# A change to a kernel

A Trainium2 kernel in raw Bass. Each change is traced through the code before it is run; then its result is given, and at the end why.

## The inputs

From the reference program:

~~~python
D_MODEL = 1024
BATCH = 1
SEQ = 256
DEPTH = 2
CTX_LEN = 256
GRID_W = 64
N_HEADS = 16
HEAD_DIM = D_MODEL // N_HEADS
D_FF = 2816
N_MIXERS = 2
NA_KH_MAX = 8
NA_KW = 16
NA_QC = 16
NA_KBW = 2 * NA_KW
CONV_W = 3
ROPE_BASE = 10000.0
N_MOD = 9
N_NA_LAYERS = (DEPTH + N_MIXERS - 1) // N_MIXERS
N_CONV_LAYERS = DEPTH // N_MIXERS
DN_ALPHA = (2.0 * DEPTH) ** 0.25
DN_BETA = (8.0 * DEPTH) ** -0.25
LN_EPS = 1e-6
N_META = 16
CHUNK = 128
PAD = CHUNK
ROPE_THETA = 10000.0
EPS = 1e-6
LB_FLOOR = 1e-30
RET_HEADS = 4
RET_DK = 128
RET_DV = 256
HG_HEADS = 8
HG_DK = 128
HG_DV = 128
DA_HEADS = 8
DA_DH = 64
DA_DV = 2 * DA_DH
N_BRANCH = 3
BRANCH_WIDTH = 1024
Q_BLOCK = 128
MASK_VALUE = -1e30
RET_QK_W = RET_HEADS * RET_DK
RET_V_W = RET_HEADS * RET_DV
HG_K_W = HG_HEADS * HG_DK
HG_V_W = HG_HEADS * HG_DV
DA_QK_W = DA_HEADS * 2 * DA_DH
DA_V_W = DA_HEADS * DA_DV
IN_WIDTH = sum(IN_SPLITS)
F32 = jnp.float32
_drawn_inputs = setup_inputs
def setup_inputs(seed=0):
    out = dict(first_inputs(seed))
    for name, value in second_inputs(seed + 1).items():
        if name != "x":
            out[name + "_2"] = value
    return out
def setup_inputs(seed=0):
    import zlib
    import numpy as np
    out = dict(_drawn_inputs(seed))
    spreads = {}
    factors = {'na_rpb': 26.951,
     'hg_lb_2': 13.119,
     'da_subln_g_2': 4.827,
     'norm_ffn_g_2': 2.842,
     'ffn_conv_b_2': 5.51,
     'norm_final_g_2': 8.114}
    for name, (base, spread) in spreads.items():
        noise = np.random.default_rng([zlib.crc32(name.encode()), seed]).standard_normal(out[name].shape)
        drawn = base * np.exp(spread * noise) if base else spread * noise
        out[name] = jnp.asarray(drawn.astype(out[name].dtype))
    for name, factor in factors.items():
        out[name] = (out[name] * factor).astype(out[name].dtype)
    return out
~~~

## The kernel

This version passes the check below. Parts that the changes do not touch are left out, as marked.

~~~python
from contextlib import ExitStack
import math
import numpy as np
import concourse.bass as bass
from concourse import mybir
F32 = mybir.dt.float32
F32R = mybir.dt.float32r
I32 = mybir.dt.int32
ALU = mybir.AluOpType
ACT = mybir.ActivationFunctionType
AX = mybir.AxisListType
P = 128
D = 1024
KT = D // P
F = 2816
FT = F // P
SEQ = 256
CTX = 256
N_META = 16
T1 = SEQ + CTX
T2 = N_META + SEQ
DEPTH = 2
PW = 512
UW = 256
NSLOT = 4
SHALLOW = ((0, 4), (4, 4))
DEEP = ((0, 4), (4, 4), (8, 4), (12, 4), (16, 3), (19, 3))
ADA = DEPTH * 9 * D // PW
# ... lines 29 to 35 stand in the diff
HH = 8
DH = 8
ALPHA = (2.0 * DEPTH) ** 0.25
EPS = 1e-6
IN_W = 13312
TURN = 4
# ... lines 42 to 44 left out
COLS = {}
_at = 0
for _name, _n in (("c", 2 * KT), ("ada_b", DEPTH * 9 * KT), ("ln_g", DEPTH * 3 * KT), ("ln_b", DEPTH * 3 * KT),
                  ("mix_g", DEPTH * KT), ("ffn_g", DEPTH * KT), ("final_g", KT), ("sc_w", 3 * KT),
                  ("conv_w", DEPTH * 3 * 2 * FT), ("conv_b", DEPTH * 2 * FT), ("hg_lb", DEPTH * KT),
                  ("subln", DEPTH), ("lam", DEPTH * 4)):
    COLS[_name] = _at
    _at += _n
NCOL = _at
# ... lines 54 to 90 left out
    for key, dim in (("_r", 128), ("_d", 64)):
# ... lines 92 to 116 left out
def gemm_steps(w):
    steps = []
    def add(name, units, src, layer=0, t0=0, T=SEQ, kch=SHALLOW, unroll=False):
        steps.append(dict(name=name, units=units, src=src, layer=layer, t0=t0, T=T, kch=kch, unroll=unroll))
    def plain(ap, col0=0):
        v = ap.rearrange("(k p) n -> p k n", p=P)
        def src(u, k0, nk):
# ... lines 124 to 127 left out
    def paired(ap, first, second):
        v = ap.rearrange("(k p) n -> p k n", p=P)
        def src(u, k0, nk):
# ... lines 131 to 155 left out
    for layer in range(DEPTH):
        w_in = w["w_in_2"][layer]
        for n, kinds in enumerate(((("store", 4, 0, 0), ("store", 4, 1024, 8), ("gate", 4, 2048, 16)),
# ... lines 159 to 161 left out
            for kind, units, at, tile in kinds:
# ... lines 163 to 168 left out
                steps[-1]["rope"] = {0: {1: (0, 1), 2: (2, 3), 3: (4, 5)}, 1024: {0: (6, 7)},
                                     7168: {u: (2 * u - 2, 2 * u - 1) for u in range(1, 8)}}.get(at, {})
                steps[-1]["values"] = {2048: 0, 6144: 1, 7168: 2}.get(at)
# ... lines 172 to 179 left out
        add("conv", FT, paired(w["w_ffn_in_2"][layer], 0, F), layer, t0=needed(layer), T=T2)
# ... lines 181 to 183 left out
    U, S = 0, 0
    for s in steps:
        s["U0"], s["S0"] = U, S
        U += s["units"]
# ... lines 188 to 199 stand in the diff
    ctx = ExitStack()
    with ctx:
        def sem(name):
            return ctx.enter_context(nc.semaphore(name))
        base = 16512
        arena = nc.sbuf_usable_end - 64
        class Region:
            def __init__(self, at):
                self.at = at
            def take(self, name, shape, dt=F32):
                off = (self.at + 31) // 32 * 32
                size = 4 * int(np.prod(shape[1:]))
                self.at = off + size
                assert self.at <= arena, (name, self.at, arena)
                return nc.alloc_sbuf_tensor_at(name, shape, dt, offset=off)
        R = Region(base)
        raw = R.take("raw", [P, NSLOT, 4, UW])
        high = R.take("high", [P, NSLOT, 4, UW], F32R)
        low = R.take("low", [P, NSLOT, 4, UW], F32R)
        x_at = R.at
        X = R.take("X", [P, KT, T1])
        cols = R.take("cols", [P, NCOL])
# ... lines 222 to 226 left out
        rs_at = (R.at + 31) // 32 * 32
        RS = R.take("RS", [P, 2, T1])
        epsc = R.take("epsc", [P, 2])
        dst = R.take("dst", [P, 4, 4])
        common_end = R.at
        A = Region(common_end)
        XX = A.take("XX", [P, 2, KT, T1], F32R)
        XH, XL = XX[:, 0, :, :], XX[:, 1, :, :]
        xl_at = A.at - 4 * KT * T1
        ACC = Region(xl_at).take("ACC", [P, T1])
        inner = A.at
        GG = A.take("GG", [P, 2, FT, T1], F32R)
        GH, GL = GG[:, 0, :, :], GG[:, 1, :, :]
        GU = Region(inner).take("GU", [P, 4, T1])
        A2 = Region(inner)
        TC = A2.take("TC", [P, KT, T1])
        TQ = A2.take("TQ", [P, KT, T1])
        E1 = Region(A.at)
        e1_at = (A.at + 31) // 32 * 32
        SG = E1.take("SG", [P, 2, T1])
# ... lines 247 to 263 stand in the diff
        NV = A4.take("NV", [P, 4, D])
        NVT = A4.take("NVT", [P, KT, T1])
        TBZ = A4.take("TBZ", [P, NH * 6 * GRID_W + CTX])
        TB = TBZ[:, 0:NH * 6 * GRID_W].rearrange("p (h j c) -> p h j c", j=6, c=GRID_W)
        NT = Region(A4.at - 4 * (NH * 6 * GRID_W + CTX) - 4 * KT * T1)
        SB = NT.take("SB", [P, 4, T1])
        PT = NT.take("PT", [P, 4, T1])
        SB2 = Region(e1_at).take("SB2", [P, 2, T1])
        nst = A4.take("nst", [P, 6, 4])
        A5 = Region(inner + 2 * 4 * FT * T1 // 2)
        UP = A5.take("UP", [P, KT, SEQ + 2])
        CV = A5.take("CV", [P, KT, SEQ])
        A5.at = max(A5.at, e1_end)
        con2 = Region(arena // 32 * 32 - 4 * NC2 - 32).take("con2", [P, NC2])
        B = Region(common_end)
        H = B.take("H", [P, KT, T2])
        NHh = B.take("NHh", [P, KT, T2], F32R)
        nhl_at = B.at
        NHl = B.take("NHl", [P, KT, T2], F32R)
        SQ = Region(nhl_at).take("SQ", [P, KT, T2])
        b_inner = B.at
        Y = B.take("Y", [P, KT, T2])
        oh_at = B.at
        OH = B.take("OH", [P, KT, T2], F32R)
# ... lines 288 to 291 left out
        MI = B.take("MI", [P, 24, T2])
        MJ = B.take("MJ", [P, 8, T2])
        MG = B.take("MG", [P, 8, T2])
        assert B.at <= arena - 4 * NC2 - 96
        QB = Region(oh_at).take("QB", [P, KT, T2])
        QB1 = Region(x_at).take("QB1", [P, KT, T2])
        DEC = Region(x_at).take("DEC", [P, 3 * RH, T2])
        GR1 = Region(x_at + 4 * KT * T2).take("GR1", [P, 6, T2])
        GR2 = Region(con1_at + 4 * P).take("GR2", [P, 2, T2])
        GR = Region(x_at).take("GR", [P, KT, T2])
        AM = Region(ol_at).take("AM", [P, KT, T2])
        B2 = Region(b_inner)
        G2H = B2.take("G2H", [P, FT, T2], F32R)
        G2L = B2.take("G2L", [P, FT, T2], F32R)
        CB = B2.take("CB", [P, 4, T2])
        SG2 = B2.take("SG2", [P, 4, T2])
        assert B2.at <= arena - 4 * NC2 - 96
        TN = Region(b_inner).take("TN", [P, KT, T2])
        PS = ctx.enter_context(nc.psum_tensor("PS", [P, 8, PW], F32))
# ... lines 311 to 315 left out
        s_raw = [sem(f"raw_slot{q}_loaded") for q in range(NSLOT)]
        s_part = [sem(f"ada_slot{q}_loaded") for q in range(len(parts_at))]
        s_raw0 = [sem(f"raw_first_panel{n}_loaded") for n in range(ADA_FIRST)]
        s_high = sem("high_chunks")
# ... lines 320 to 325 stand in the diff
        s_added = sem("high_products_added")
        s_gb = sem("conv_hidden_ready")
        s_hh = sem("hidden_high")
        s_hl = sem("hidden_low")
        s_adarow = sem("ada_row_ready")
# ... lines 331 to 333 left out
        s_adacols = sem("ada_columns_turned")
# ... lines 335 to 350 left out
        s_res = sem("residual_ready")
        s_chain = sem("dve_chain")
# ... lines 353 to 372 left out
        def ahead(s, i, p):
            nch = len(s["kch"])
            for c in range(nch):
                S = s["S0"] + 2 * nch * i + nch * p + c + NSLOT
                nk = s["kch"][c + NSLOT][1] if c + NSLOT < nch else 4
                yield S, slot_of(s, p, c), nk, not isinstance(S, int) or S < n_chunks
        def behind(eng, s, split, epilogue, second=None, between=None, after=None, ahead_of=None):
            def two(i, first=False):
                for p in range(2):
# ... lines 382 to 386 left out
                    if first and not p and between:
# ... lines 388 to 397 left out
            if not s.get("begun"):
# ... lines 399 to 405 left out
        def unit_of(S):
            s = next(s for s in reversed(steps) if s["S0"] <= S)
            return s["U0"] + (S - s["S0"]) // len(s["kch"])
        def previous(A):
            return next((B for B in range(A - 1, -1, -1) if part_slot[B] == part_slot[A]), None)
# ... lines 411 to 421 stand in the diff
        def flat(ap):
            return ap.rearrange("p a t -> p (a t)")
        def bc(ap, n):
            return bass.AP(ap.tensor, ap.offset, [ap.ap[0], [0, n], *ap.ap[1:]])
# ... lines 426 to 435 left out
        SUM_BANK, VAR_BANK, COL_BANK, ROW_BANK = 4, 5, 5, 6
        def bank(p, j, n=1):
            return PS[:, 2 * p + j:2 * p + j + n, :]
        def ones_pair(b, src, T, v):
            for k in (2 * v, 2 * v + 1):
                last = nc.tensor.matmul(PS[:, b, 0:T], ones[:], src[:, k, 0:T], start=(k == 0), stop=(k == KT - 1))
# ... lines 442 to 563 left out
        def tail_logs(act, layer, n, half):
# ... lines 565 to 572 left out
            src = PS[:, 2 + 2 * half:4 + 2 * half, :].rearrange("p b (h t) -> p (b h) t", h=2)
# ... lines 574 to 598 left out
        def values_pe(pe, s, n):
            t0, wd = CHUNKS[n]
            src = (MI[:, 8:16, :], MJ, MI[:, 16:24, :])[s["values"]]
# ... lines 602 to 615 left out
        def rope_pe(pe, s, tiles, freed):
            first = rope_first(s)
            rot = cc("rot_d" if s["at"] == 7168 else "rot_r", P)
            pe.wait_ge(s_free, freed)
            for u in tiles:
                if first + u >= 2:
                    pe.wait_ge(s_rope1, first + u - 1)
                nc.tensor.matmul(PS[:, 6 + u % 2, 0:T2], rot, MI[:, u, :], start=True, stop=True).then_inc(s_rot, 1)
        def rope_dve(dve, s, tiles):
            first = rope_first(s)
            sin = cc("sin_d" if s["at"] == 7168 else "sin_r")
            for u in tiles:
                dve.wait_ge(s_rot, first + u + 1)
                if u >= 2:
                    dve.wait_ge(s_rope2, first + u - 1)
                nc.vector.tensor_tensor(EX[:, u % 2, :], PS[:, 6 + u % 2, 0:T2], sin,
                                        ALU.mult).then_inc(s_rope1, 1)
            for u in tiles:
                dve.wait_ge(s_rope1, first + u + 1)
                dve.wait_ge(s_ropec, first + u + 1)
                nc.vector.tensor_tensor(MI[:, u, :], MI[:, u, :], EX[:, u % 2, :], ALU.add).then_inc(s_rope2, 1)
        def rope_pool(pool, s, n):
            first = rope_first(s)
            cos = cc("cos_d" if s["at"] == 7168 else "cos_r")
            for u in range(n):
                pool.wait_ge(s_rot, first + u + 1)
# ... lines 642 to 836 left out
        def da_act(act, layer, early_split, early_gate):
# ... lines 838 to 846 left out
            for t in range(DU + 7):
# ... lines 848 to 876 left out
                if t in DA_FILLS:
                    x = DA_FILLS.index(t)
                    if x % 2:
                        act.wait_ge(s_chunk, merge_step(layer, 2)["S0"] + x + 5)
# ... lines 881 to 1194 left out
        def hg_dve(dve, link, layer, early_split, early_gate):
# ... lines 1196 to 1210 left out
            def pick_level(n, c):
# ... lines 1212 to 1214 left out
                parts = [(c * P, P, PS[:, level_banks(n, c):level_banks(n, c) + 2, :])]
# ... lines 1216 to 1218 left out
                for t0, wd, src in parts:
                    src = src.rearrange("p a (h t) -> p (a h) t", t=wd)
# ... lines 1221 to 1297 left out
        def na_values_act(act, h):
            n, a = divmod(h, 2)
            act.wait_ge(s_nvt, h + 1)
            nc.scalar.copy(NV[:, n, a * PW:(a + 1) * PW], PS[:, SUM_BANK, :]).then_inc(s_nvc, 1)
# ... lines 1302 to 1319 left out
        def na_pe(pe, U_end):
# ... lines 1321 to 1325 left out
            for j in range(NU // 2 + 3):
                if j == 1:
                    pe.wait_ge(s_nvc, KT)
                    pe.wait_ge(s_mod, ADA // TURN)
# ... lines 1330 to 1459 left out
        def rms_act(act, m):
# ... lines 1461 to 1464 left out
            nc.scalar.activation(RS[:, 1, 0:T2], RS[:, 0, 0:T2], ACT.Exp, scale=-0.5).then_inc(s_rrd, 1)
# ... lines 1466 to 1469 left out
        def rms_dve(dve, m, name, layer):
# ... lines 1471 to 1476 left out
            for k in range(KT):
                out = s_rmod if m < 4 else s_modd_final
                nc.vector.scalar_tensor_tensor(TN[:, k, :], H[:, k, :], col(name, layer * KT + k),
                                               RS[:, 1, 0:T2], ALU.mult, ALU.mult).then_inc(out, 1)
# ... lines 1481 to 1486 left out
        def _(sp):
            def ada_src(n, c):
                layer, i = divmod(n, ADA // DEPTH)
                v = w["ada_w"][layer].rearrange("(k p) n -> p k n", p=P)
                return [v[:, 2 * c + x, PW * i:PW * i + PW] for x in range(2)]
            def load(dst, loaded, parts):
                for src, ks, ns in parts:
                    sp.dma_start(dst[:, ks, ns], src).then_inc(loaded, 16)
            def load_ada(dst, loaded, n, c):
                for x, src in enumerate(ada_src(n, c)):
                    d = dst[:, 2 * x:2 * x + 2, :].rearrange("p a n -> p (a n)")
                    sp.dma_start(d, src).then_inc(loaded, 16)
# ... lines 1499 to 1510 stand in the diff
                for c, (k0, nk) in enumerate(s["kch"]):
                    S, slot = S0 + c, slot_of(s, p, c)
                    if not isinstance(S, int) or S >= NSLOT:
                        sp.wait_ge(s_low, S + 1)
                    if not isinstance(S, int) or S:
                        load(raw[:, slot], s_raw[slot], s["src"](u, k0, nk))
                    for A in issued_after(S):
                        load_part(A)
            for n in (0, 2, 1, 3):
                if n == 1:
                    load(raw[:, 0], s_raw[0], steps[0]["src"](0, *SHALLOW[0]))
                for c in range(4):
                    load_ada(raw0[:, 4 * FIRST_PLACE[n] + c], s_raw0[n], n, c)
            for s in steps:
                nch = len(s["kch"])
                if rolled(s):
                    with sp.Fori(0, s["units"] // 2) as i:
                        for p in range(2):
                            load_unit(s, 2 * i + p, p, s["S0"] + nch * (2 * i + p))
                else:
                    for u in range(s["units"]):
                        load_unit(s, u, u % 2, s["S0"] + nch * u)
            sp.wait_ge(s_modd_final, KT)
            sp.dma_start(out_d, TN[:, :, N_META:T2]).then_inc(s_out, 16)
            sp.wait_ge(s_out, 16)
        @block.tensor
        def _(pe):
            for _ in range(4):
                pe.sem_inc(s_chunk, 1)
            norms = rmss = 0
            def ada_part(n, c):
                t, x = divmod(n, TURN)
                if n < ADA_FIRST:
                    src = raw0[:, 4 * FIRST_PLACE[n] + c]
                    if c == 0:
                        pe.wait_ge(s_raw0[n], 128)
                    rows, first, final = ROW_BANK + n % 2, n < 2, n >= 2
                else:
                    A = 4 * (n - ADA_FIRST) + c
                    src = parts_at[part_slot[A]]
                    pe.wait_ge(s_part[part_slot[A]], 32 * part_slot[:A + 1].count(part_slot[A]))
                    if x == 0 and c == 0:
                        pe.wait_ge(s_adarow, max(1, t - 1))
                    rows, first, final = ROW_BANK + t % 2, x == 0, x == TURN - 1
                for y in range(2):
                    k = 2 * c + y
                    h, g = divmod(k, 4)
                    last = nc.tensor.matmul(PS[32 * g:32 * g + 32, rows, :],
                                            SCW[:, k, SC0 - 2 * x:SC0 - 2 * x + 32],
# ... lines 1560 to 1565 stand in the diff
                    pe.wait_ge(s_mod, t)
                else:
                    pe.wait_ge(s_mod0, 1)
                if pairs_done[0]:
                    pe.wait_ge(s_nr1, pairs_done[0])
                turns_done[0] = t + 1
                ada_fold().then_inc(s_adacols, 1)
            def ada_fold():
                for j in range(4):
                    last = nc.tensor.matmul(PS[:, COL_BANK, 2 * TURN * j:2 * TURN * (j + 1)],
                                            adarow[:, j * P:(j + 1) * P], con1[:, C1["fold"]:C1["fold"] + 2 * TURN],
# ... lines 1577 to 1579 left out
            for n in (0, 2, 1, 3):
# ... lines 1581 to 1584 left out
                for c in range(4):
                    ada_part(n, c)
            def early_chunk(s, x):
                u, c = divmod(x, 2)
                S, b = s["S0"] + x, early_bank(s["n"], u)
                pe.wait_ge(s_low, S + 5)
# ... lines 1591 to 1602 left out
                last.then_inc(s_chunk, 1)
            def early_piece(s, i):
# ... lines 1605 to 1607 left out
                pe.wait_ge(s_low, s["S0"] + x + 5)
# ... lines 1609 to 1617 left out
                if j:
                    last.then_inc(s_chunk, 1)
                elif c:
                    last.then_inc(s_filled, 1)
            for n_step, s in enumerate(steps):
# ... lines 1623 to 1635 left out
                def rows_ready(u, c, k_end):
# ... lines 1637 to 1640 left out
                    if len(s["kch"]) > 2:
                        pe.wait_ge(s_hl, s["hid0"] + 2 - FT + k_end)
                    if name == "add" and len(s["kch"]) == 2:
                        pe.wait_ge(s_yl, 2 * s["layer"] + c + 1)
                    if name == "res" and s["r"] == 1 and s["layer"]:
                        pe.wait_ge(s_hl, s["hid0"] + 2 * c)
                def gemm_unit(u, p, S, slot0):
                    kch = s["kch"]
                    for c, (k0, nk) in enumerate(kch):
                        pe.wait_ge(s_low, S + c + 5)
# ... lines 1651 to 1655 left out
                        slot = (slot0 + c) % NSLOT
                        for j in range(2):
                            if isinstance(S, int) and S + c == 0 and j == 1:
                                ada_columns(0)
                            out = bank(p, j)[:, :, t0:T].rearrange("p a n -> p (a n)")
                            for k in range(nk):
                                if name in ("glu", "v", "cgate") and (rolled(s) or not u) and j == 0:
                                    pe.wait_ge(s_xl, KT * norms + k0 + k + 1)
                                if s.get("after_rms") and (rolled(s) or not u) and j == 0 and k % 2 == 0:
                                    pe.wait_ge(s_rxl, 4 * (rmss - 1) + (k0 + k) // 2 + 1)
                                wh = high[:, slot, k, j * P:(j + 1) * P]
                                wl = low[:, slot, k, j * P:(j + 1) * P]
                                xh, xl = mh[:, k0 + k, t0:T], ml[:, k0 + k, t0:T]
                                begin, end = k0 + k == 0, c == len(kch) - 1 and k == nk - 1
                                if wide(s, u):
                                    two = bank(p, j).rearrange("p a (x n) -> p (a x) n", x=2)
                                    both = (XX if mh is XH else GG)[:, :, k0 + k, 0:T]
# ... lines 1673 to 1677 left out
                                        last = nc.tensor.matmul(two, wh, both, start=False, stop=end)
                                    continue
                                nc.tensor.matmul(out, wh, xh, start=begin, stop=False)
                                nc.tensor.matmul(out, wh, xl, start=False, stop=False)
# ... lines 1682 to 1688 stand in the diff
                            na_values_pe(pe, s["halves"][u])
                def sum_pair(v):
                    pe.wait_ge(s_acc, 5 * (norms + 1))
                    nc.tensor.matmul(PS[:, SUM_BANK, 0:T], ones[:], row_acc(T), start=True, stop=False)
# ... lines 1693 to 1695 left out
                if rolled(s):
                    with pe.Fori(0, s["units"] // 2) as i:
                        for p in range(2):
                            gemm_unit(2 * i + p, p, s["S0"] + nch * (2 * i + p), slot_of(s, p, 0))
                else:
                    if s.get("norm") and norms == 0:
                        pe.wait_ge(s_ones, 1)
                    for u in range(s.get("begun", 0), s["units"]):
                        gemm_unit(u, u % 2, s["S0"] + nch * u, slot_of(s, u % 2, 0))
                        if s["U0"] + u - 1 in turn_unit:
                            ada_columns(turn_unit.index(s["U0"] + u - 1))
                        if s.get("at") == 9216 and u == 1:
                            lambda_pe(pe, s["layer"])
                        if s.get("at") == 7168 and u == 0:
                            pe.wait_ge(s_lame, s["layer"] + 1)
                        if s.get("values") is not None and u < 3:
# ... lines 1712 to 1714 left out
                if s.get("norm"):
                    sum_pair(3).then_inc(s_sum, 1)
                    keep_busy(pe, 3)
                    if norms == 0:
                        pe.wait_ge(s_mod, sum(U is None or U + 1 < U_end for U in turn_unit))
# ... lines 1720 to 1759 left out
        def _(act):
            norms = rmss = 0
            def split_high(S, slot, nk):
                act.wait_ge(s_raw[slot], 8 * (S - slot) + 32)
                act.wait_ge(s_chunk, S + 1)
                nc.scalar.copy(high[:, slot, 0:nk, :], raw[:, slot, 0:nk, :]).then_inc(s_high, 1)
# ... lines 1766 to 1778 left out
            def residual_rows(m, T):
                for k in range(KT):
# ... lines 1781 to 1783 left out
                    nc.scalar.activation(dst, TC[:, k, 0:T], ACT.Identity, bias=sm("xb")[:, k:k + 1],
                                         scale=sm("xg")[:, k:k + 1]).then_inc(s_res, 1)
# ... lines 1786 to 1790 left out
            nc.scalar.activation(scf[:, 0:2 * KT], cin, ACT.Sigmoid).then_inc(s_silu, 1)
# ... lines 1792 to 1799 left out
            def early_sigmoid(u, s):
# ... lines 1801 to 1811 left out
                act.wait_ge(s_chunk, s["S0"] + 2 * u + 6)
                nc.scalar.activation(merge_room(s["n"], u), PS[:, b:b + 2, 0:T2], ACT.Sigmoid).then_inc(s_act, 1)
            def early_logits(s):
                b = early_bank(1, 0)
                act.wait_ge(s_chunk, s["S0"] + 6)
                nc.scalar.copy(merge_room(1, 0), PS[:, b:b + 2, 0:T2]).then_inc(s_logits, 1)
            for n_step, s in enumerate(steps):
                name, T = s["name"], s["T"]
                def epilogue(u, p):
                    U = s["U0"] + u
                    done = s["S0"] + len(s["kch"]) * (u + 1) + 4
                    if name == "glu" and wide(s, u):
                        act.wait_ge(s_chunk, done)
                        ps = bank(p, 0, 2).rearrange("p a (x n) -> p a x n", x=2)
                        nc.scalar.copy(gate_sums(p), ps[:, :, 1, :]).then_inc(s_act, 1)
                    elif name == "glu":
                        act.wait_ge(s_hl, s["hid0"] + u + 1)
                        act.wait_ge(s_chunk, done)
                        nc.scalar.activation(SG[:, p:p + 1, 0:T], bank(p, 0)[:, :, 0:T],
                                             ACT.Sigmoid).then_inc(s_act, 1)
                    elif name == "cgate":
                        act.wait_ge(s_chunk, done)
                        act.wait_ge(s_free, U + 1)
                        nc.scalar.copy(SG[:, p:p + 1, 0:T], bank(p, 0)[:, :, 0:T]).then_inc(s_act, 1)
                    elif name in ("gate", "mgate"):
                        act.wait_ge(s_chunk, done)
# ... lines 1838 to 1840 left out
                    elif name == "forget":
                        act.wait_ge(s_chunk, done)
# ... lines 1843 to 1846 left out
                    elif name == "conv":
                        if not isinstance(u, int) or u:
                            conv_high(u - 1, 1 - p)
                        act.wait_ge(s_chunk, done)
# ... lines 1851 to 1859 left out
                def second(u, p):
                    U = s["U0"] + u
                    if name == "glu":
                        act.wait_ge(s_free, U + 3)
                        if wide(s, u):
                            act.wait_ge(s_hl, s["hid0"] + u + 1)
# ... lines 1866 to 1868 left out
                        nc.scalar.copy(GH[:, bass.ds(u, 1), 0:T], SG[:, p:p + 1, 0:T]).then_inc(s_hh, 1)
                    elif name == "bgate":
                        act.wait_ge(s_free, U + 3)
                        nc.scalar.copy(GH[:, bass.ds(2 * u, 2), 0:T],
                                       SG[:, p, :].rearrange("p (a t) -> p a t", a=2)).then_inc(s_hh, 1)
# ... lines 1874 to 1879 left out
                if name == "cgate":
                    act.wait_ge(s_hl, s["hid0"] + 2)
# ... lines 1882 to 1909 left out
                if s.get("norm"):
# ... lines 1911 to 1919 left out
                    nc.scalar.activation(RS[:, 1, 0:T], RS[:, 0, 0:T], ACT.Exp, scale=-0.5).then_inc(s_rdev, 1)
# ... lines 1921 to 1929 left out
                    if norms == 6:
                        act.wait_ge(s_res, 6 * KT + KT)
# ... lines 1932 to 1954 left out
        def _(dve):
            chain = [0]
            def link(ins):
                chain[0] += 1
                ins.then_inc(s_chain, 1)
                dve.wait_ge(s_chain, chain[0])
            norms = rmss = 0
            for _ in range(4):
                dve.sem_inc(s_low, 1)
            for _ in range(2):
                dve.sem_inc(s_free, 1)
            def split_low(S, slot, nk):
# ... lines 1967 to 1972 stand in the diff
                return [mod[:, c, at + x * KT:at + (x + 1) * KT] for x in range(3)]
            def columns(m):
                layer, r = divmod(m, 3)
                ng = layer * 3 + r - 1
# ... lines 1977 to 1982 left out
            def norm_vectors(m):
                if m < 5:
                    dve.wait_ge(s_mod, (6 * (m + 1) + 3) // TURN + 1)
                    columns(m + 1)
                al = ALPHA if m < 5 else 1.0
# ... lines 1988 to 1994 stand in the diff
                for k in range(4 * hf, 4 * hf + 4):
                    for c in range(T // SEQ):
                        t = slice(c * SEQ, (c + 1) * SEQ)
                        last = nc.vector.tensor_scalar(TQ[:, k, t], src[:, k, t], sm("ag", c)[:, k:k + 1],
# ... lines 1999 to 2005 left out
            def scaled(k, T):
                for c in range(T // SEQ):
                    t = slice(c * SEQ, (c + 1) * SEQ)
                    last = nc.vector.scalar_tensor_tensor(TQ[:, k, t], TC[:, k, t], sm("ag", c)[:, k:k + 1],
                                                          RS[:, 1, t], ALU.mult, ALU.mult)
# ... lines 2011 to 2018 left out
            def first_columns(hf):
                k = slice(4 * hf, 4 * hf + 4)
                for c in range(2):
                    shift, scale, _ = vectors(0, c)
                    nc.vector.tensor_scalar(sm("ag", c)[:, k], scale[:, k], 1.0, None, ALU.add)
# ... lines 2024 to 2030 stand in the diff
            def ada_turns(U):
                if U in turn_unit:
                    ada_rows(turn_unit.index(U))
                if U - 1 in turn_unit:
                    ada_modulation(turn_unit.index(U - 1))
            def ada_modulation(t):
                dve.wait_ge(s_adacols, t + 1)
                ada_biased(t, slice(0 if t else 1, TURN, 1 if t else 2)).then_inc(s_mod, 1)
            def ada_biased(t, panels):
                parts = PS[:, COL_BANK, 0:8 * TURN].rearrange("p (j x c) -> p c x j", j=4, c=2)
                at = slice(4 * TURN * t, 4 * TURN * (t + 1))
                bias = col("ada_b", 4 * TURN * t, 4 * TURN).rearrange("p (x j) -> p x j", j=4)
                for c in range(2):
                    dst = mod[:, c, at].rearrange("p (x j) -> p x j", j=4)
                    last = nc.vector.tensor_tensor(dst[:, panels], parts[:, c, panels], bias[:, panels], ALU.add)
# ... lines 2046 to 2048 left out
            nc.vector.memset(SCW[:], 0.0).then_inc(s_sc4, 1)
            dve.wait_ge(s_silu, 1)
            dve.wait_ge(s_sc4, 1)
            cin = cols[:, COLS["c"]:COLS["c"] + 2 * KT].rearrange("p (c k) -> p c k", c=2)
# ... lines 2053 to 2058 stand in the diff
            ada_biased(0, slice(0, TURN, 2)).then_inc(s_mod0, 1)
            dve.wait_ge(s_mod0, 1)
            first_columns(0)
            dve.wait_ge(s_tokens, 48)
            modulated(0, X, T1)
            split_low(0, 0, 4)
            x_low(0, 0, T1)
# ... lines 2066 to 2070 left out
            modulated(1, X, T1)
            x_low(0, 1, T1)
            for S in range(2, NSLOT):
                split_low(S, S, 4)
            def early_low(x, s):
                split_low(s["S0"] + NSLOT + x, x, 4)
# ... lines 2077 to 2083 left out
            for n_step, s in enumerate(steps):
# ... lines 2085 to 2087 left out
                def epilogue(u, p):
                    U = s["U0"] + u
# ... lines 2090 to 2096 left out
                    elif name == "res":
                        dve.wait_ge(s_chunk, done)
                        if u == 0:
                            dve.wait_ge(s_res, KT * (norms + 1))
# ... lines 2101 to 2116 left out
                    elif name in ("q", "k", "v"):
                        dve.wait_ge(s_chunk, done)
# ... lines 2119 to 2124 left out
                    elif name == "cgate":
# ... lines 2126 to 2130 left out
                        for tap in range(3):
                            w_tap = col("sc_w", tap * KT + u)
                            x = UP[:, f, tap:tap + SEQ]
                            if tap == 0:
                                ins = nc.vector.tensor_scalar(CV[:, f, :], x, w_tap, None, ALU.mult)
                            else:
                                ins = nc.vector.scalar_tensor_tensor(CV[:, f, :], x, w_tap, CV[:, f, :],
                                                                     ALU.mult, ALU.add)
                            ins.then_inc(s_mid, 1)
                            dve.wait_ge(s_mid, s["mid0"] + 3 * u + tap + 1)
                    elif name == "bgate":
                        dve.wait_ge(s_chunk, done)
                        dve.wait_ge(s_hl, s["hid0"] + u + 1)
# ... lines 2144 to 2146 left out
                    elif name == "store":
                        dve.wait_ge(s_chunk, done)
# ... lines 2149 to 2161 left out
                    elif name == "branch":
                        dve.wait_ge(s_chunk, done)
# ... lines 2164 to 2171 left out
                    elif name == "add":
                        dve.wait_ge(s_chunk, done)
# ... lines 2174 to 2176 left out
                    elif name == "conv":
                        for j in range(2):
# ... lines 2179 to 2181 left out
                            for tap in (1, 0):
                                sh = 2 - tap
                                c = CB[:, 2 * p + j:2 * p + j + 1, sh:T2]
                                ins = nc.vector.scalar_tensor_tensor(
                                    c, ps[:, :, 0:T2 - sh], col("conv_w", (3 * s["layer"] + tap) * 2 * FT + ft), c,
                                    ALU.mult, ALU.add)
                                if tap == 1:
                                    ins.then_inc(s_mid, 1)
                                    dve.wait_ge(s_mid, s["mid0"] + 4 * u + (1, 3)[j])
                                else:
                                    ins.then_inc(s_mid if j == 0 else s_free, 1)
                def second(u, p):
# ... lines 2194 to 2199 left out
                    elif name == "conv":
# ... lines 2201 to 2204 left out
                        dve.wait_ge(s_hl, s["hid0"] + u + 1)
# ... lines 2206 to 2246 left out
                if s.get("norm"):
# ... lines 2248 to 2257 left out
                    if m < 5:
                        dve.wait_ge(s_mod, (6 * (m + 1) + 5) // TURN + 1)
# ... lines 2260 to 2297 left out
        def _(pool):
            pool.sem_inc(s_hl, 1)
            pool.sem_inc(s_hl, 1)
            pool.dma_start(cols[:], cols_d).then_inc(s_tokens, 16)
# ... lines 2302 to 2306 left out
            for k in range(KT):
                nc.gpsimd.tensor_scalar(X[:, k, :], X[:, k, :], ALPHA, None, ALU.mult).then_inc(s_res, 1)
            pool.dma_start(rpb_skew, bass.AP(rpb_d.tensor, 0, [[0, GRID_W], [RPB_W, NH * 7], [1, RPB_W]])
                           ).then_inc(s_skew_out, 16)
            def hidden_low(s, u, p):
# ... lines 2312 to 2323 left out
                nc.gpsimd.tensor_tensor(out, x, h.bitcast(F32), ALU.subtract).then_inc(s_hl, 1)
            def add_rows(s, n):
                acc = row_acc(s["T"])
                for k in range(1, 6):
# ... lines 2328 to 2331 left out
                    before = X[:, 0, 0:s["T"]] if k == 1 else acc
                    nc.gpsimd.tensor_tensor(acc, before, X[:, k, 0:s["T"]], ALU.add).then_inc(s_acc, 1)
# ... lines 2334 to 2341 left out
            for s in steps:
# ... lines 2343 to 2357 left out
                if s["name"] == "res" and s["layer"] == 0 and s["r"] == 0:
# ... lines 2359 to 2361 left out
                    for j in range(6):
                        pool.wait_ge(s_free, U_end + 3 + j // 2)
                        for rp in range(2):
                            src = bass.AP(rpb_skew.tensor, (1 - rp + j) * RPB_W + GRID_W - 1,
                                          [[NH * 7 * RPB_W - 1, GRID_W], [7 * RPB_W, NH], [1, GRID_W]])
                            pool.dma_start(TB[64 * rp:64 * rp + 64, :, j, :], src).then_inc(s_bias, 16)
# ... lines 2368 to 2383 left out
def kernel(**inputs):
# ... lines 2385 to 2393 left out
    cols = np.concatenate([
# ... lines 2395 to 2413 left out
~~~

## The check

Each version is built for the chip and then run in the instruction-level simulator with its race detector on. The run must end, and the outputs must be finite and agree with the reference within bounds. A version can fail by a data race, a semaphore race, a deadlock, NaN or inf, wrong values, a read of memory that it has not written, or a refusal by the build. The simulator fills memory that was never written with NaN and refuses most reads of bytes that still belong to an earlier tile.

## Change 1, to the kernel above

~~~diff
--- before.py
+++ after.py
@@ -29,7 +29,9 @@
 ADA_FIRST = 4
 FIRST_PLACE = (0, 2, 1, 3)
 ADA_PARTS = 4 * (ADA - ADA_FIRST)
-ADA_HOSTS = ((0, 32, 80), (44, 24, 24), (68, 16, 24))
+ADA_HOSTS = ((2, 16, 32, 4), (18, 11, 16, 1), (30, 11, 16, 1), (46, 9, 16, 1), (56, 9, 16, 1), (66, 9, 16, 1),
+             (76, 8, 16, 2))
+ON_DVE = range(3, 8)
 NH, HD = 16, 64
 GRID_W, GRID_H = 64, SEQ // 64
 RH = 4
@@ -188,12 +190,14 @@
         S += s["units"] * len(s["kch"])
     return steps, S
 def part_hosts():
-    return [S0 + x * n // parts for S0, n, parts in ADA_HOSTS for x in range(parts)]
+    return [S0 + x // group * group * n // parts for S0, n, parts, group in ADA_HOSTS for x in range(parts)]
 HOST = part_hosts()
 def ada_parts(S):
     return [A for A in range(ADA_PARTS) if HOST[A] == S] if isinstance(S, int) else ()
+def turn_of(A):
+    return 1 + A // (4 * TURN)
 def turn_host(t):
-    return HOST[4 * TURN * t - 1]
+    return HOST[4 * TURN * t - 1] + (2 if t in ON_DVE else 0)
 RPB_W = 128
 def two_block_kernel(nc, w, tokens, meta, cols_d, const1_d, const2_d, rpb_d, rpb_skew, out_d):
     steps, n_chunks = gemm_steps(w)
@@ -247,17 +251,28 @@
         SC0 = 2 * (TURN - 1)
         SCW = E1.take("SCW", [P, KT, SC0 + 32])
         adarow = E1.take("adarow", [P, T1])[:]
+        acc2 = E1.take("acc2", [P, PW])[:]
+        ONEW = E1.take("ONEW", [P, 2 * TURN + 31])
+        silu = E1.take("silu", [P, 2 * KT])
         e1_end = E1.at
         A3 = Region(inner)
         raw0 = A3.take("raw0", [P, 4 * ADA_FIRST, 4, UW])
         scf = A3.take("scf", [P, 4 * 2 * KT])
         parts_at = [Region(at).take(f"part{q}", [P, 4, UW]) for q, at in enumerate(
-            [inner + 4 * T1 * f for f in (16, 18, 20, FT + 16, FT + 18, FT + 20)]
-            + [inner + 4 * T1 * 2 * FT - 4 * 4 * UW])]
-        parts_at += [Region(e1_at).take("part_sg", [P, 4, UW]), Region(rs_at).take("part_rs", [P, 4, UW])]
-        TAIL, PSG, PRS = 6, 7, 8
-        part_slot = [A % 6 if A < 80 else (PSG, PRS)[A % 2] if A < 104 else (PSG, TAIL)[A % 2]
-                     for A in range(ADA_PARTS)]
+            [inner + 4 * T1 * f for f in (FT + 20, FT + 18, FT + 16, 20, 18, 16)]
+            + [common_end + 4 * T1 * f for f in (0, 2, 4, 6, KT + 1, KT + 3, KT + 5)]
+            + [inner + 4 * T1 * (2 * FT - 2), inner, inner + 4 * T1 * 2])]
+        ROWS, TAIL, TOP = range(6, 13), 13, (14, 15)
+        def part_room(S):
+            if S < 44:
+                return range(6) if S < 32 else (0, 1, 3, 4) if S < 36 else (0, 3)
+            return ROWS if S < 68 else (TAIL, *TOP)
+        part_slot = []
+        for A in range(ADA_PARTS):
+            used = {q: B for B, q in enumerate(part_slot)}
+            part_slot.append(min(part_room(HOST[A]), key=lambda q: used.get(q, -1)))
+        def ada_acc(t, x):
+            return (acc2, adarow)[x - 2] if x > 1 else (RS if t < 5 else SG)[:, x, :]
         A4 = Region(inner)
         NQ = A4.take("NQ", [P, KT, SEQ])
         NK = A4.take("NK", [P, KT, T1])
@@ -320,6 +335,8 @@
         s_low = sem("low_chunks")
         s_chunk = sem("chunks_multiplied")
         s_ada = sem("ada_parts_multiplied")
+        s_adak = sem("ada_parts_accumulated")
+        s_adasum = sem("ada_panels_summed")
         s_free = sem("units_evacuated")
         s_act = sem("act_epilogue")
         s_mid = sem("dve_epilogue_steps")
@@ -411,11 +428,15 @@
         issue = []
         for A in range(ADA_PARTS):
             before = previous(A)
-            due = HOST[before] + 4 if before is not None else {PSG: 47, PRS: 47, TAIL: 71}.get(part_slot[A], 1)
+            first = 3 + max(0, A - 1) if HOST[A] < 44 else 52 + (HOST[A] - 46) if HOST[A] < 68 else 75
+            due = HOST[before] + 8 if before is not None else first
             issue.append(max([due] + issue[-1:]))
-        assert all(at <= HOST[A] + 4 for A, at in enumerate(issue))
+        assert all(at <= HOST[A] + 8 for A, at in enumerate(issue))
         def issued_after(S):
             return [A for A in range(ADA_PARTS) if issue[A] == S] if isinstance(S, int) else ()
+        sum_after = {turn_host(t): t for t in ON_DVE}
+        def parts_done(A, dve):
+            return sum((turn_of(B) in ON_DVE) == dve for B in range(A + 1)) + (0 if dve else 4 * ADA_FIRST)
         turn_unit = [None] + [unit_of(turn_host(t)) for t in range(1, ADA // TURN)]
         def col(name, n=0, w=1):
             return cols[:, bass.ds(COLS[name] + n, w)]
@@ -1499,12 +1520,17 @@
             def load_part(A):
                 slot, before = part_slot[A], previous(A)
                 if before is not None:
-                    sp.wait_ge(s_ada, 4 * ADA_FIRST + before + 1)
-                elif slot == PSG:
-                    sp.wait_ge(s_hl, FT + 2)
+                    if turn_of(before) in ON_DVE:
+                        sp.wait_ge(s_adak, parts_done(before, True))
+                    else:
+                        sp.wait_ge(s_ada, parts_done(before, False))
+                elif slot in ROWS:
+                    sp.wait_ge(s_chunk, steps[1]["S0"] + 4)
                 elif slot == TAIL:
                     sp.wait_ge(s_chunk, steps[2]["S0"] + 4)
-                elif slot < 3:
+                elif slot in TOP:
+                    sp.wait_ge(s_res, KT + 4)
+                elif slot > 2:
                     sp.wait_ge(s_ada, 4 * ADA_FIRST)
                 load_ada(parts_at[slot], s_part[slot], ADA_FIRST + A // 4, A % 4)
             def load_unit(s, u, p, S0):
@@ -1560,6 +1586,14 @@
                                             src[:, 2 * y:2 * y + 2, :].rearrange("p a n -> p (a n)"),
                                             start=(first and h == 0), stop=(final and h == 1))
                 last.then_inc(s_ada, 1)
+            def ada_sum(t):
+                pe.wait_ge(s_adak, parts_done(4 * TURN * t - 1, True))
+                pe.wait_ge(s_adarow, t - 1)
+                for x in range(TURN):
+                    last = nc.tensor.matmul(PS[32 * x:32 * x + 32, ROW_BANK + t % 2, :],
+                                            ONEW[:, 2 * (TURN - x) - 1:2 * (TURN - x) + 31], ada_acc(t, x),
+                                            start=True, stop=True)
+                last.then_inc(s_adasum, 1)
             def ada_columns(t):
                 pe.wait_ge(s_adarow, t + 1)
                 if t:
@@ -1682,7 +1716,10 @@
                                 last = nc.tensor.matmul(out, wl, xh, start=False, stop=end)
                         last.then_inc(s_chunk, 1)
                         for A in ada_parts(S + c):
-                            ada_part(ADA_FIRST + A // 4, A % 4)
+                            if turn_of(A) not in ON_DVE:
+                                ada_part(ADA_FIRST + A // 4, A % 4)
+                        if isinstance(S, int) and S + c in sum_after:
+                            ada_sum(sum_after[S + c])
                         if not rolled(s) and c == 0 and u in s.get("pairs", ()):
                             na_rope_pe(pe, s["pairs"][u])
                         if not rolled(s) and c == 1 and u in s.get("halves", ()):
@@ -1967,6 +2004,28 @@
                 dve.wait_ge(s_high, S + 1)
                 nc.vector.tensor_tensor(low[:, slot, 0:nk, :], raw[:, slot, 0:nk, :],
                                         high[:, slot, 0:nk, :].bitcast(F32), ALU.subtract).then_inc(s_low, 1)
+                for A in ada_parts(S - NSLOT if isinstance(S, int) else S):
+                    if turn_of(A) in ON_DVE:
+                        ada_accumulate(A)
+            def ada_accumulate(A):
+                t, x, c = turn_of(A), A // 4 % TURN, A % 4
+                slot = part_slot[A]
+                dve.wait_ge(s_part[slot], 32 * part_slot[:A + 1].count(slot))
+                if x == 0 and c == 0 and t - 1 in ON_DVE:
+                    dve.wait_ge(s_adasum, t - ON_DVE[0])
+                if x == 3 and c == 0:
+                    dve.wait_ge(s_adacols, t)
+                for y in range(2):
+                    k = 2 * c + y
+                    src, acc = flat(parts_at[slot][:, 2 * y:2 * y + 2, :]), ada_acc(t, x)
+                    if k == 0:
+                        ins = nc.vector.tensor_scalar(acc, src, silu[:, k:k + 1], None, ALU.mult)
+                    else:
+                        ins = nc.vector.scalar_tensor_tensor(acc, src, silu[:, k:k + 1], acc, ALU.mult, ALU.add)
+                    if y == 0:
+                        link(ins)
+                ins.then_inc(s_adak, 1)
+                dve.wait_ge(s_adak, parts_done(A, True))
             def vectors(m, c):
                 layer, r = divmod(m, 3)
                 at = 9 * KT * layer + 3 * r * KT
@@ -1988,7 +2047,7 @@
                 link(nc.vector.tensor_scalar(sm("xg"), col("ln_g", m * KT, KT), al, None, ALU.mult))
                 link(nc.vector.tensor_scalar(sm("xb"), col("ln_b", m * KT, KT), al, None, ALU.mult))
             def gates(m):
-                for c in range(2 if m < 2 else 1):
+                for c in range(2 if m < 1 else 1):
                     link(nc.vector.tensor_scalar(sm("gate", c), vectors(m, c)[2], 0.5 if m % 3 != 1 else 1.0, None,
                                                  ALU.mult))
             def modulated(hf, src, T):
@@ -2024,7 +2083,10 @@
                     last = nc.vector.tensor_copy(sm("ab", c)[:, k], shift[:, k])
                 link(last)
             def ada_rows(t):
-                dve.wait_ge(s_ada, 4 * TURN * (t + 1))
+                if t in ON_DVE:
+                    dve.wait_ge(s_adasum, t - ON_DVE[0] + 1)
+                else:
+                    dve.wait_ge(s_ada, parts_done(4 * TURN * t - 1, False))
                 if t:
                     dve.wait_ge(s_adacols, t)
                 nc.vector.tensor_copy(adarow, PS[:, ROW_BANK + (t % 2 if t else 1), :]).then_inc(s_adarow, 1)
@@ -2053,6 +2115,9 @@
             sig = scf[:, 0:2 * KT].rearrange("p (c k) -> p c k", c=2)
             for c in range(2):
                 nc.vector.tensor_tensor(SCW[:, :, SC0 + c], cin[:, c, :], sig[:, c, :], ALU.mult).then_inc(s_sc4, 1)
+            link(nc.vector.tensor_tensor(silu[:], cols[:, COLS["c"]:COLS["c"] + 2 * KT], scf[:, 0:2 * KT], ALU.mult))
+            link(nc.vector.memset(ONEW[:], 0.0))
+            link(nc.vector.memset(ONEW[:, 2 * TURN - 1:2 * TURN], 1.0))
             dve.wait_ge(s_ada, 2 * TURN)
             nc.vector.tensor_copy(adarow, PS[:, ROW_BANK, :]).then_inc(s_row0, 1)
             dve.wait_ge(s_col0, 1)
~~~

### Trace

1. The diff, hunk by hunk.
 - `ADA_HOSTS` gets seven entries with a group size; `ON_DVE = range(3, 8)`.
 - `part_hosts`, `turn_of` and `turn_host` change; DVE turns are hosted two chunks later.
 - SBUF: `acc2`, `ONEW` and `silu` are added; part slots are re-placed as 0-5 in GG, `ROWS` in XX, `TAIL`, and `TOP` at the start of `inner`; `ada_acc` lies in RS, SG, `acc2` and `adarow`.
 - Semaphores `s_adak` and `s_adasum` are added.
 - Issue schedule and `load_part` waits change.
 - PE: `ada_sum` is added; `ada_part` is skipped for DVE turns.
 - DVE: `ada_accumulate` is called from `split_low`; `ada_rows` waits change; `silu` and `ONEW` are set up.
 - `gates` uses `m < 1` for the second column set.

2. Host numbers. ADA = 2*9*1024/512 = 36, so there are 9 turns and ADA_PARTS = 128. The entries sum to 32 + 6*16 = 128. `glu` has 22 units of 2 chunks (S 0..43). The next step uses `DEEP`, 6 chunks for each of 4 units of 256 columns (S 44..67); the old host entry (44, 24, 24) agrees.
 - Turns 1 and 2 have hosts 2, 4, ..., 16, four parts each.
 - Turn 3 has 18..28, turn 4 30..40, turn 5 46..54, turn 6 56..64, turn 7 66..74, turn 8 76..83.
 - `turn_host` gives 8, 16, 30, 42, 56, 66, 76, 83 for t = 1..8.

3. First slots. A part is 4096 bytes, two T1 rows. `raw0` covers GG rows 0..31. Slots 3-5 (GH rows 20, 18, 16) lie in it, and `elif slot > 2` waits for `s_ada` 16, all first panels multiplied. Slots 0-2 are GG rows 38..43, beyond `raw0` and `scf`. This closes.

4. ROWS and TAIL. ROWS take XX rows 0..7 and 9..14, leaving row 8 to ACC. The wait `s_chunk >= 48` means chunks 0..43 are done (the count begins at 4), so glu has finished reading XX. TAIL waits for 72, so chunk 67 is done. For TOP, `s_res >= 12` means residual rows 0..3 were produced from TC; some other readers of TC and the order of the q, k and v steps are in lines left out.

5. Can the loads starve their consumers? `issue[A] <= HOST[A] + 8`. At S = HOST+8, SP waits for `s_low >= HOST+9`, which is met by the low part of chunk HOST+4. `split_low` raises `s_low` before it calls `ada_accumulate`, so the load is released before its consumer waits. This closes.

6. Operands. The accumulations take a `[P,1]` fp32 scalar from `silu` and SBUF tensors, legal on DVE. `k` indexes `silu` for 0..7 of condition 0 only. In `ada_accumulate`, `silu[:, k]` therefore carries c = 0 alone, and `ONEW` sends one column to row 2x of the fold. Condition 1 is left at zero for turns 3..7. That is harmless only if later norms need one condition; `gates` is cut to `m < 1`, in keeping. Turn 3 holds panels 12..15, which start at m = 2 (six panels per m). This closes as intended.

7. PSUM rows. `ada_sum(t)` overwrites bank 6 + t%2, last used by turn t-2. `pe.wait_ge(s_adarow, t - 1)` means `ada_rows(0..t-2)` have copied. This closes.

8. The SG accumulator. For turn 5, is SG free when DVE writes `SG[:, 0]` at host 46? `split_low(50)` needs `s_high >= 51`, hence `s_chunk >= 51`, so chunk 46 is done. Chunk 46 has k_end 12 and needs only `s_hl >= 14`. ACT's last glu wait, `s_hl >= hid0 + 22`, covers the low parts of units 0..19. The old slot in SG waited for `s_hl` FT + 2, and that wait is gone. Pool's low split of unit 20 may still read SG, but its operand is in lines left out (2312-2323). This is a possible race.

9. The wait on `adarow`. `if x == 3 and c == 0: dve.wait_ge(s_adacols, t)`. `s_adacols` rises once per `ada_columns`, so value t means `ada_columns(0..t-1)`. PE calls these, `ada_columns(0)` apart, after a whole unit: `if s["U0"] + u - 1 in turn_unit`. Panel 3 begins at part 12 of a turn.
 - t = 3: host 18 + 132//16 = 26. `turn_unit[2]` = 8, so `ada_columns(2)` comes after unit 9, chunk 19. It precedes.
 - t = 4: host 38. `turn_unit[3]` = 15, after unit 16, chunk 33. It precedes.
 - t = 5: host 46 + 108//16 = 52. `turn_unit[4]` = 21, after unit 22, chunk 49. It precedes.
 - t = 6: host 56 + 6 = 62. `turn_host(5)` = 56, unit 22 + 12//6 = 24, so `ada_columns(5)` follows unit 25, that is chunks 62..67.
 - t = 7: host 72. `turn_unit[6]` = 25, after unit 26, chunk 69. It precedes.

10. Does t = 6 close a cycle? DVE runs host 62 inside `split_low(66)`, because `ada_parts(S - NSLOT)` gives 62. It raises `s_low` to 4 + 67 = 71, accumulates, and at part 92 (x = 3, c = 0) waits for `s_adacols >= 6`. Only turns 0..4 have folded, so the value is 5.
 PE has the low parts for chunks 62..66. For chunk 67, `pe.wait_ge(s_low, S + c + 5)` asks for 72. The missing increment comes from `split_low(67)`, later on DVE's own stream and behind its wait.
 `ada_columns(5)`, the only sixth increment, is issued after `gemm_unit` of unit 25 returns, after chunk 67. Each engine waits for the other.

11. Could another increment rescue it? `s_low` gets four initial increments and one for each `split_low`; `early_low` also goes through `split_low`, for later steps. `s_adacols` is raised in `ada_columns` alone among the printed lines. `ahead` yields chunks in rising order, so 67 cannot precede 66 on DVE. The Trainium skill states that each engine has its own instruction stream and synchronises only through semaphores, so nothing passes the blocked wait.

12. Weighing. The cycle is certain on every schedule from printed lines. The SG reuse at host 46 would come earlier in time but hangs on lines left out, so it ranks second. The forecast is a deadlock between PE and DVE's `s_adacols` wait for turn 6.

Verdict before the run: it deadlocks (chance of passing: 5 in 100).

### Result

The version failed with a data race.

~~~text
RaceCondition: Single-core race (core 0)
WRITE(SG_67) without proper synchronization with prior op READ(SG_67) which is Pool instruction #38, but this WRITE is only synchronized with Pool instructions through #37.
Prior Instruction I-26384 :  PL TensorTensor wait:S[hidden_high]>=21 out=[dt.float32r@GG_63_set+21504:[[22528, 128], [1, 512]]] in=[dt.float32@SG_67_set:[[1024, 128], [1, 512]], dt.float32@GG_63_set+10240:[[22528, 128], [1, 512]]] op=AluOpType.subtract  update:S[hidden_low]++1
Current Instruction I-21970 : DVE TensorScalarPtr wait:S[ada_panels_summed]>=2 out=[dt.float32@SG_67_set:[[1024, 128], [1, 512]]] in=[dt.float32@part6_81_set:[[1024, 128], [1, 512]], dt.float32@silu_72_set:[[16, 128], [1, 1]]] op0=AluOpType.mult reverse0=False op1=AluOpType.bypass reverse1=False apply_transpose=False is_tensor_scalar_addr=False is_scalar_tensor_tensor=False is_tensor_tensor_scan=False negate_second_output=False  update:S[dve_chain]++1
~~~

## Trying a fix

Step 8: Pool's read of `SG_67` at hidden_high 21, unit 20, races DVE's turn-5 write. DVE needs `s_hl` at `FT + 2`, also covering unit 21. Step 10's cycle stands behind it: turn 5 hosted over 8 chunks gives `turn_host(5)` 55, folding after unit 24, chunk 61.

~~~diff
--- before.py
+++ after.py
@@ -30,5 +30,5 @@
 FIRST_PLACE = (0, 2, 1, 3)
 ADA_PARTS = 4 * (ADA - ADA_FIRST)
-ADA_HOSTS = ((2, 16, 32, 4), (18, 11, 16, 1), (30, 11, 16, 1), (46, 9, 16, 1), (56, 9, 16, 1), (66, 9, 16, 1),
+ADA_HOSTS = ((2, 16, 32, 4), (18, 11, 16, 1), (30, 11, 16, 1), (46, 8, 16, 1), (56, 9, 16, 1), (66, 9, 16, 1),
              (76, 8, 16, 2))
 ON_DVE = range(3, 8)
@@ -2014,4 +2014,6 @@
                 if x == 0 and c == 0 and t - 1 in ON_DVE:
                     dve.wait_ge(s_adasum, t - ON_DVE[0])
+                if t == 5 and x == 0 and c == 0:
+                    dve.wait_ge(s_hl, FT + 2)
                 if x == 3 and c == 0:
                     dve.wait_ge(s_adacols, t)
~~~

`s_hl` at 24 counts Pool's reads of both SG halves, and PE needs that count by chunk 49 anyway, so the wait should add no cycle. `ada_columns(5)` now precedes chunk 62, so `split_low(66)` can pass. Loads keep `issue[A] <= HOST[A] + 8`. The remaining risk is reuse of the TOP or ROWS slots around the first norm, which rests on left-out lines. Chance of passing: 66 in 100.

The patched version passed the check.

The check's pass confirms that the wait closes the race. It does not show that the host change was needed, since no run tested either part of the patch alone, and the patched version was not run on a chip. The patch cures the fault. DVE may now stand still until Pool has read both halves of `SG`, and turn 5 is spread over 8 chunks, no longer 9. `turn_host` with `+ 1` would also give 55 for turn 5, but would move the other DVE turns.

## Why change 1 failed

A write must be synchronised with an earlier read of the same bytes by another engine; the check's race detector asks for that. The Trainium skill's architecture overview calls unsynchronised access by parallel engines a real hazard. Before the change, the load into `part_sg` carried `sp.wait_ge(s_hl, FT + 2)`; the change dropped it. A chip could thus corrupt unit 20's low half, depending on timing (not run).

The trace in hindsight. Step 8 found the pair and the missing wait, then closed with "This is a possible race". Step 12 ranked it second because it "hangs on lines left out", and so the verdict named the wrong first failure. The printed code pointed further: ACT refills `SG[:, p:p + 1, 0:T]` only after `s_hl` >= `hid0 + u + 1`, Pool subtracts `h` from `x` and raises `s_hl`, and the removed line guarded the same bytes. The checker asks for an ordering, so the missing edge fails as surely as a cycle, and host 46 precedes host 62.

Steps 9 to 11 count hosts and units correctly, but PE would stop earlier than at chunk 67, in `ada_sum(6)` after chunk 66, at its `s_adak` wait. On the printed lines the failing version would also deadlock there had it run on (not run). The patched version lacks this cycle: `ada_columns(5)` comes after chunk 61, before PE needs the low part that DVE would withhold.

To carry over. When a change gives a reused buffer a new writer and drops the old writer's wait, list the accesses which that wait covered and look for a wait that orders the new first write after all of them. An unordered pair met earlier outranks a later deadlock.
